# A change to a kernel

A Trainium2 kernel in raw Bass. Each change is traced through the code before it is run; then its result is given, and at the end why.

## The inputs

From the reference program:

~~~python
D_MODEL = 1024
BATCH = 1
SEQ = 256
DEPTH = 2
GRID_W = 64
CTX_LEN = 256
HEAD_DIM = 64
A_HEADS = 8
A_KV_HEADS = 2
B_HEADS = 8
NB_KH_MAX = 8
NB_KW = 16
C_HEADS = 16
C_KV_HEADS = 2
C_WINDOW = 128
Q_BLOCK = 128
D_FF = 2816
CONV_W = 3
ROPE_THETA = 10000.0
LN_EPS = 1e-5
RMS_EPS = 1e-6
NEG = -1e30
DN_ALPHA = (2 * DEPTH) ** 0.25
DN_BETA = (8 * DEPTH) ** -0.25
N_EVEN = (DEPTH + 1) // 2
N_ODD = DEPTH // 2
A_Q = A_HEADS * HEAD_DIM
A_KV = A_KV_HEADS * HEAD_DIM
B_W = B_HEADS * HEAD_DIM
EVEN_IN = A_Q + 2 * A_KV + 3 * B_W
EVEN_MIX = A_Q + B_W
C_Q = C_HEADS * HEAD_DIM
C_KV = C_KV_HEADS * HEAD_DIM
ODD_IN = C_Q + 2 * C_KV
ODD_MIX = C_Q
CHUNK = 64
EPS = 1e-6
MLA_HEADS = 6
MLA_Q_RANK = 256
MLA_KV_RANK = 128
MLA_NOPE = 64
MLA_ROPE = 32
MLA_V = 64
DIFF_HEADS = 6
DIFF_QK = 32
DIFF_V = 2 * DIFF_QK
CH_HEADS = 4
CH_HD = 64
CH_LEFT = 8
CH_BAND = (CH_LEFT + 1) * CHUNK
REL_MAX = 256
N_REL = REL_MAX + CHUNK
MLA_WIDTH = MLA_HEADS * MLA_V
DIFF_WIDTH = DIFF_HEADS * DIFF_V
def setup_inputs(seed=0):
    out = dict(first_inputs(seed))
    for name, value in second_inputs(seed + 1).items():
        if name != "x":
            out[name + "_2"] = value
    return out
def setup_inputs(seed=0):
    import zlib
    import numpy as np
    out = dict(_drawn_inputs(seed))
    spreads = {}
    factors = {'ev_q_gain': 8.0,
     'ev_k_gain': 8.0,
     'ev_rpb': 8.0,
     'od_sink': 8.0,
     'ffn_conv_b': 6.391,
     'attn_norm_2': 4.201,
     'mla_q_norm_2': 8.0,
     'mla_kv_norm_2': 6.359,
     'diff_norm_2': 32.078,
     'mla_out_norm_2': 23.999,
     'chunk_out_norm_2': 26.579,
     'ffn_norm_2': 7.429,
     'ffn_conv_b_2': 6.984,
     'final_norm_2': 26.992}
    for name, (base, spread) in spreads.items():
        noise = np.random.default_rng([zlib.crc32(name.encode()), seed]).standard_normal(out[name].shape)
        drawn = base * np.exp(spread * noise) if base else spread * noise
        out[name] = __import__('jax').numpy.asarray(drawn.astype(out[name].dtype))
    for name, factor in factors.items():
        out[name] = (out[name] * factor).astype(out[name].dtype)
    return out
~~~

## The kernel

This version passes the check below. Parts that the changes do not touch are left out, as marked.

~~~python
from contextlib import ExitStack
import numpy as np
import concourse.bass as bass
from concourse import mybir
F = mybir.dt.float32
R = mybir.dt.float32r
I32 = mybir.dt.int32
ALU = mybir.AluOpType
ACT = mybir.ActivationFunctionType
AX = mybir.AxisListType.X
ALPHA = float((2 * 2) ** 0.25)
NEG = -1e30
# ... lines 13 to 15 left out
LN_EPS, EPS = 1e-5, 1e-6
# ... lines 17 to 25 left out
    def up(self, *keys, by=1):
        self.n += by
        for key in keys:
            self.value[key] = self.n
        return self.sem, by
    def at(self, key):
        return self.sem, self.value.get(key, 1)
    def last(self):
        return self.sem, self.n
# ... lines 35 to 37 left out
    def wait_ge(self, sem, value):
        if self.seen.get(sem, 0) < value:
            self.seen[sem] = value
            self.engine.wait_ge(sem, value)
# ... lines 42 to 74 left out
def chunk_order():
# ... lines 76 to 86 left out
    for f in range(NT):
        o.append(("up0", f, CH, "split"))
        if 0 <= f - 2 < NSUM:
            o.append(("ada1", 8 + f - 2, CH, "sum"))
# ... lines 91 to 95 left out
    held = (0, 1, 2, 3, 4, 5, 9, 6, 7, 10, 8)
    o += [("down1", c, CH, "split") for c in held]
    for l in range(2):
# ... lines 99 to 104 left out
        o += [(f"fout{l}", c, CH, "split") for c in held]
# ... lines 106 to 109 left out
def _build(nc, T, ctx):
    def sb(name, shape, dt=F):
        return ctx.enter_context(nc.sbuf_tensor(name, shape, dt))
    X = sb("X", [128, 4, 1024])
# ... lines 114 to 138 left out
    psum = ctx.enter_context(nc.psum_tensor("ps", [128, 4096], F))
    ps = [psum[:, 512 * i:512 * i + 512] for i in range(8)]
    S = Signals(nc, ctx)
# ... lines 142 to 151 left out
    def vec(name, i=0, w=None):
# ... lines 153 to 155 left out
    def AR(off, *shape):
        n = int(np.prod(shape))
        v = arena[:, off:off + n]
        if len(shape) == 2:
            return v.rearrange("p (a b) -> p a b", a=shape[0])
        if len(shape) == 3:
            return v.rearrange("p (a b c) -> p a b c", a=shape[0], b=shape[1])
        if len(shape) == 4:
            return v.rearrange("p (a b c d) -> p a b c d", a=shape[0], b=shape[1], c=shape[2])
        return v
# ... lines 166 to 170 left out
    for j in range(len(ORDER)):
        if j not in SLOT:
            SLOT[j] = (j - sum(x < j for x in SLOT if SLOT[x] >= NRAW)) % NRAW
# ... lines 174 to 181 left out
    HELD = ("down1", "fout0", "fout1")
# ... lines 183 to 199 left out
        return [after(J[name, c + 1 if c >= nk2 - 3 else c])]
    def place_used(j):
        name = ORDER[j][0]
        if j not in HOME:
            return [(S.proj, ("use", TURNS[NTH[j] - NSPL]))] if NTH[j] >= NSPL else []
        return {"fin0": [(S.val, (("b2", 0), 10))], "fin1": [(S.val, (("b2", 1), 10))], "up0": [(S.val, ("ev", 23))],
# ... lines 206 to 211 stand in the diff
    turn = [0]
    def take_turn(key):
        turn[0] += 1
        SIDE[key] = "act" if turn[0] % 2 else "dve"
    def copied(key):
        return (S.ea if SIDE.get(key) == "act" else S.ev).at(key)
    col_n = [128]
    def cols(key, n):
        if len(key) == 3 and key[1] in ("max", "sum", "rc", "es"):
            c = 32 * ("max", "sum", "rc", "es").index(key[1]) + 4 * (key[2] % 8)
            return st[:, c:c + n]
        if key not in COLS:
            col_n[0] += n
            COLS[key] = (col_n[0] - n, col_n[0])
        return st[:, COLS[key][0]:COLS[key][1]]
    def low_done(j, half=1):
        return (S.lop if j in ON_POOL and (j, half) != (J["win0", 1], 1) else S.lo).at((j, half))
# ... lines 229 to 234 left out
    def raw_of(j):
        if SLOT[j] >= NRAW:
            return X[:, 2 * (SLOT[j] - NRAW):2 * (SLOT[j] - NRAW) + 2, :].rearrange("p a n -> p (a n)")
# ... lines 238 to 246 left out
    XH = AR(11264, 4, 1024)
    G = AR(15360, 2, 1024)
    LNG = AR(17408, 1024)
# ... lines 250 to 264 left out
        return up in ("fin0", "fin1") and 1 <= f < 20
# ... lines 266 to 276 left out
    KR = AR(4160, 256)
    VM = AR(4416, 2, 384)
    QD, KD, VD = AR(5184, 3, 256), AR(5952, 3, 256), AR(6720, 2, 384)
    QC, KC, VC = AR(7488, 2, 256), AR(8000, 2, 256), AR(8512, 2, 256)
    CB = AR(9024, 4, 256)
    DIST = AR(10048, 384)
    DT = AR(10432, 2, 384)
# ... lines 284 to 289 stand in the diff
    KY = AR(17664, 2, 32)
    Y = AR(0, 2, 256)
    def units_of(stage):
        units = []
        for h in range(0, 16, 2):
            b_, g = stage == "ev" and h >= 8, h % 8
            for t in (0, 1, 2) if stage == "ev" else t2:
# ... lines 297 to 304 left out
                for part in range(2):
                    tq = 128 * (t + part if ctx else t)
                    k0 = 256 if ctx else 256 * part
                    for r in range(2):
                        rows_ = slice(64 * r, 64 * r + 64)
                        s.append((r, slice(256 * part, 256 * part + 256), Q[rows_, tq:tq + 128], K[rows_, k0:k0 + 256]))
                for j in range(4):
                    tq = 128 * (t + j // 2 if ctx else t)
                    kt = 2 + j % 2 if ctx else j
                    v.append((slice(tq, tq + 128), [a[:, kt, c:c + 64] for a, c in V],
                              j == 0 or ctx and j == 2, j == 3 or ctx and j == 1))
                u = dict(s=s, v=v, bank=6 + h // 2 % 2, first=t == 0, t=t, h=h, kind="",
                         maps=[(r, slice(256 * p, 256 * p + 256)) for r in range(2) for p in range(2)] if ctx else
                         [(r, slice(0, 512)) for r in range(2)],
# ... lines 319 to 334 left out
    class Att2:
        n, lag = 11, 2
        tiles = (slice(0, 128), slice(128, 384))
# ... lines 338 to 348 left out
        def rows(self, i, m):
            r = 64 * (i % 2) + 32 * m if i < 6 else 64 * m
            return slice(r, r + (32 if i < 6 else 64))
# ... lines 352 to 368 left out
    def tensor_program(e, q):
# ... lines 370 to 374 left out
        def wait_bank(b):
            for signal, key in free[b]:
                q.wait_ge(*signal.at(key))
# ... lines 378 to 387 left out
        def mm3(out, A, B, first, last):
            e.matmul(out, A[0], B[0], start=first, stop=False)
            e.matmul(out, A[0], B[1], start=False, stop=False)
            return e.matmul(out, A[1], B[0], start=False, stop=last)
# ... lines 392 to 407 left out
        def ada_sums(j):
# ... lines 409 to 415 left out
            m.then_inc(*S.ada.up(("sums", j)))
            if j == 3:
                free[7] = [(S.vec, "sumrows")]
        def sums_finish():
# ... lines 420 to 422 left out
            m.then_inc(*S.adat.up("sums"))
            free[7] = [(S.mods, "sums")]
# ... lines 425 to 433 left out
        def features(key, tiles, ks, banks, wait):
            q.wait_ge(*S.cs.at("cs"))
            for k in ks:
# ... lines 437 to 440 left out
                for n_, t in enumerate(tiles):
                    m = e.transpose(ps[b][:, 128 * n_:128 * n_ + 128], XH[:, t, 128 * k:128 * k + 128], ident)
# ... lines 443 to 451 left out
        def tokens(name, i, key, tiles, xkey=None, turns=True, beside=lambda t, k: None):
            j = J[name, i]
            hv, lv = (v.rearrange("p (k n) -> p k n", k=8) for v in (hi_of(j), lo_of(j)))
            bs = {t: bank() for t in tiles}
            wait_chunk(j)
            def product(t, k):
                tk = slice(128 * t, 128 * t + 128)
                m = mm3(ps[bs[t]][:, 0:256], (xh[:, k, tk], xl[:, k, tk]), (hv[:, k, :], lv[:, k, :]), k == 0, k == 7)
# ... lines 460 to 480 left out
        def columns(name, i, n, key):
            j = J[name, i]
            hv, lv = (v.rearrange("p (k n) -> p k n", k=8) for v in (hi_of(j), lo_of(j)))
            wait_chunk(j)
            for f in range(2):
                b = bank()
                wait_bank(b)
                fs = slice(128 * f, 128 * f + 128)
                for k in range(8):
                    m = mm3(ps[b][:, 0:n], (hv[:, k, fs], lv[:, k, fs]), (xh[:, k, 0:n], xl[:, k, 0:n]), k == 0, k == 7)
# ... lines 491 to 494 left out
        def head_features(key, js, src, toks, wait, side=None):
# ... lines 496 to 508 left out
        def attention1(A, ready, fill=lambda i: None):
# ... lines 510 to 529 left out
            def values(i):
# ... lines 531 to 535 left out
                for j, (tk, v, first, last) in enumerate(u["v"]):
                    for m in range(2):
                        r = e.matmul(ps[b][64 * m:64 * m + 64, tk], v[m], A.PT[i % 2][:, m, 128 * j:128 * j + 128],
                                     start=first, stop=last)
                r.then_inc(*S.val.up((key, i)))
                if u["mix"] is not None:
                    free[b] = [(S.xl, (key, u["mix"]))]
            for i in range(A.n + A.lag + 1):
                if i < A.n:
                    scores(i)
                    fill(i)
                if 0 <= i - A.lag < A.n:
                    transposes(i - A.lag)
                if i > A.lag:
# ... lines 550 to 564 stand in the diff
                for at in xkeys(c)[1]:
                    q.wait_ge(*S.xh.at(at))
                    q.wait_ge(*S.xl.at(at))
            for c in range(nk2 - len(held)):
                ready(c)
                for t in (*range(1, ntile), 0) if c == 0 and nk2 == 4 else range(ntile):
                    for half in range(2):
                        if c == 0:
                            wait_bank(ROWS[t][half])
                        m = mms(t, c, half)
                m.then_inc(*S.proj.up(("use", J[name, c])))
            for t in range(ntile):
                for half in range(2):
                    if t == ntile - 1 and half:
# ... lines 579 to 585 stand in the diff
                        if keys:
                            m.then_inc(*S.proj.up(*keys))
                    free[ROWS[t][half]] = [(S.vec, ("taken", name, t, half))]
        def hidden(up, f, part, g, n, ks=range(8)):
            j, b = J[up, f], 2 * (f % 3) + part
            hv, lv = (v.rearrange("p (k n) -> p k n", k=8) for v in (hi_of(j), lo_of(j)))
            fs, tk = slice(128 * part, 128 * part + 128), slice(256 * g, 256 * g + n)
            for k in ks:
                m = mm3(ps[b][:, tk], (hv[:, k, fs], lv[:, k, fs]), (xh[:, k, tk], xl[:, k, tk]), k == 0, k == 7)
            return m
        def hidden_beside(up, f, part):
            j, b = J[up, f], 2 * (f % 3) + part
            hv, lv = (v.rearrange("p (k n) -> p k n", k=8) for v in (hi_of(j), lo_of(j)))
            fs = slice(128 * part, 128 * part + 128)
            both = ps[b][:, :].rearrange("p (s n) -> p s n", s=2)
            for k in range(8):
                if k < 7:
                    e.matmul(both, hv[:, k, fs], xx[:, :, k, 0:256], start=k == 0, stop=False)
                m = e.matmul(both[:, 1, :], lv[:, k, fs], xh[:, k, 0:256], start=False, stop=False)
            return e.matmul(both, hv[:, 7, fs], xx[:, :, 7, 0:256], start=False, stop=True)
# ... lines 606 to 608 left out
        def by_features(up, key, g, turn=lambda k: None):
# ... lines 610 to 619 left out
        def ffn(up, down, first, ngrp, ada_every=False):
# ... lines 621 to 646 left out
        def first_hidden(up, key, turn=lambda k: None):
# ... lines 648 to 650 left out
        def first(k, tiles=t4):
            j, half = J["ev_w_in", k // 4], k % 4 // 2
            hv, lv = (v.rearrange("p (k n) -> p k n", k=4)[:, k % 4, :] for v in (hi_of(j), lo_of(j)))
# ... lines 654 to 656 left out
            for t in tiles:
                tk = slice(128 * t, 128 * t + 128)
                m = mm3(ps[bs[t]][:, :], (xh[:, k, tk], xl[:, k, tk]), (hv, lv), k == 0, k == 7)
# ... lines 660 to 718 left out
        for key in [("vb0", 3), ("vb0", 2), ("kt", 1), ("kt", 0), ("qt", 3), ("qt", 2)]:
# ... lines 720 to 742 left out
        for part in range(2):
# ... lines 744 to 748 left out
        for part in range(2):
# ... lines 750 to 803 left out
        for l in range(2):
# ... lines 805 to 811 left out
            def first_rows(t, xs, bs):
                tk = slice(128 * t, 128 * t + 128)
                for x in xs:
                    j = J[win, x // 4]
                    hv, lv = (v.rearrange("p (k n) -> p k n", k=4) for v in (hi_of(j), lo_of(j)))
# ... lines 817 to 822 left out
                    m = mm3(ps[bs[t]][:, 0:416], (xh[:, x, tk], xl[:, x, tk]), (hv[:, x % 4, :], lv[:, x % 4, :]), x == 0, x == 7)
# ... lines 824 to 829 left out
            def part_tokens(i, part, w, bs, key, ks=range(4)):
                j = J[win, i]
                hv, lv = (v.rearrange("p (k n) -> p k n", k=4) for v in (hi_of(j), lo_of(j)))
# ... lines 833 to 835 left out
                for k in ks:
                    x = 4 * part + k
                    for t in t2:
                        tk = slice(128 * t, 128 * t + 128)
                        m = mm3(ps[bs[t]][:, 0:w], (xh[:, x, tk], xl[:, x, tk]), (hv[:, k, :], lv[:, k, :]), x == 0, x == 7)
# ... lines 841 to 845 left out
            def column(i, f):
                j, b = J[win, i], bank()
                hv, lv = (v.rearrange("p (k n) -> p k n", k=8) for v in (hi_of(j), lo_of(j)))
                fs = slice(128 * f, 128 * f + 128)
                wait_bank(b)
                for k in range(8):
                    q.wait_ge(*S.hi.at((j, k // 4)))
                    q.wait_ge(*low_done(j, k // 4))
                    m = mm3(ps[b][:, 0:256], (hv[:, k, fs], lv[:, k, fs]), (xh[:, k, 0:256], xl[:, k, 0:256]), k == 0, k == 7)
# ... lines 855 to 857 left out
            def chunk_values(t):
                j, b = J[win, 9], bank()
                hv, lv = (v.rearrange("p (k n) -> p k n", k=8) for v in (hi_of(j), lo_of(j)))
                tk = slice(128 * t, 128 * t + 128)
                wait_chunk(j)
                wait_bank(b)
                for k in range(8):
                    m = mm3(ps[b][:, 0:256], (xh[:, k, tk], xl[:, k, tk]), (hv[:, k, :], lv[:, k, :]), k == 0, k == 7)
# ... lines 866 to 886 left out
            def up_queries():
                j = J[f"uq{l}", 0]
                hv, lv = (v.rearrange("p (k n) -> p k n", k=2) for v in (hi_of(j), lo_of(j)))
# ... lines 890 to 901 left out
            def up_keys():
                j = J[f"ukv{l}", 0]
                hv, lv = hi_of(j), lo_of(j)
# ... lines 905 to 913 left out
            def up_values():
                j = J[f"ukv{l}", 0]
                hv, lv = hi_of(j), lo_of(j)
                for t, b in enumerate((4, 6)):
                    wait_bank(b)
                    tk = slice(256 + 128 * t, 384 + 128 * t)
# ... lines 920 to 992 left out
            def mean_square(name, blocks, b):
# ... lines 994 to 998 left out
                m.then_inc(*S.proj.up(("ms", name, l)))
                free[b] = [(S.vec, ("ms", name, l))]
            at = {"d": [(6, 7), (0, 1)], "m": [(6, 7), (0, 1)], "c": [(2, 3), (4, 5)]}
            def out(name, t, ks, first, last, c=None):
# ... lines 1003 to 1005 left out
                tk = slice(256 + 128 * t, 384 + 128 * t)
                for half in range(2):
                    ns = slice(512 * half, 512 * half + 512)
                    for k in ks:
                        j = J[f"wout{l}", k // 2]
                        hv, lv = (v.rearrange("p (k n) -> p k n", k=2)[:, k % 2, :] for v in (hi_of(j), lo_of(j)))
# ... lines 1012 to 1117 left out
    def copies_heads(copy, key, js, dst, ntok, scale=None, wait=()):
        for j in js:
            k = (key, j)
            copy(k, dst[:, j, 0:ntok], ps[BANK.get(k, 0)][:, 0:ntok], (S.tr, k), scale, wait)
# ... lines 1122 to 1125 left out
    QK.sort(key=lambda tile: tile[0])
# ... lines 1127 to 1151 left out
        prior = {("f", 0, 1): ("f", 0, 0), ("f1", 1): ("f1", 0)}.get(key)
        return (key, k - 4) if k >= 4 else (prior, k + 4) if prior else None
    def feature_scales(key, k):
        if key[0] in ("f", "f1"):
# ... lines 1156 to 1161 left out
    def scalar_program(e, q):
        def copy(key, dst, src, ready, scale=None, wait=()):
# ... lines 1164 to 1168 left out
            (e.mul(dst, src, scale) if scale else e.copy(dst, src)).then_inc(*S.ea.up(key))
# ... lines 1170 to 1187 left out
        def features(key, ks=range(8), wait=()):
            for k in ks:
# ... lines 1190 to 1194 left out
                if feature_kind(key) == "each":
                    e.mul(dst, src, s).then_inc(*S.xh.up((key, k)))
                    continue
                if by_act(key, k):
# ... lines 1199 to 1201 left out
                    e.activation(feature_slot(k), src, ACT.Identity, bias=s2, scale=s).then_inc(*S.act.up(("feat", key, k)))
                q.wait_ge(*(S.act if by_act(key, k) else S.vec).at(("feat", key, k)))
                e.copy(dst, feature_slot(k)).then_inc(*S.xh.up((key, k)))
        def qk(tile):
# ... lines 1206 to 1212 left out
            if norm:
                q.wait_ge(*S.ea.last())
                e.activation(y, x, ACT.Square).then_inc(*S.act.up(("sq", key)))
            if nh == 2:
                e.copy((VA if norm else VA1)[:, t, :], o[:, 128:256]).then_inc(*S.ea.up(("va" if norm else "ova", t)))
        def attention1(A, used, fill=lambda i: None, ahead=lambda i: None):
# ... lines 1219 to 1225 left out
            def softmax(i):
# ... lines 1227 to 1232 left out
                for n, (m, ks) in enumerate(u["maps"]):
                    e.activation(A.P[A.slot(i)][:, m, ks], A.scores(i)[:, m, ks], ACT.Exp, bias=mx[:, n:n + 1],
                                 scale=-1.0 if key == "od" or u["h"] >= 8 else 1.0, accum_out=sm[:, n:n + 1]).then_inc(
# ... lines 1236 to 1256 left out
        def out_rows(name, nk2, before=lambda c: None):
# ... lines 1258 to 1261 left out
        def layer_rows(l, which, t):
            q.wait_ge(*S.vec.at(("shift", l, which, t)))
            e.activation(XH[:, t, :], XH[:, t, :], ACT.Identity, bias=cols(("shift", l, which, t), 1),
                         scale=cols(("lnr", l, which, t), 1)).then_inc(*S.act.up(("xh", l, which, t)))
        def square(key, t, half, wait):
            hs = slice(512 * half, 512 * half + 512)
            q.wait_ge(*wait[0].at(wait[1]))
            e.activation(XH[:, t, hs], X[:, t, hs], ACT.Square, scale=1 / 32,
                         accum_out=cols((key, t, "s"), 2)[:, half:half + 1]).then_inc(*S.act.up(("sum", key, t, half)))
        def rms_half(key):
            q.wait_ge(*S.gps.at(("rs", key, 1)))
            for q_ in (2, 3):
                w = slice(256 * q_, 256 * q_ + 256)
                e.mul(XH[:, 1, w], X[:, 1, w], cols((key, 1, "r"), 1)).then_inc(*S.act.up(("xr", *key, 1, q_)))
        def rms_first(key):
            q.wait_ge(*S.gps.at(("rs", key, 0)))
            for half in range(2):
                hs = slice(512 * half, 512 * half + 512)
                e.mul(XH[:, 0, hs], X[:, 0, hs], cols((key, 0, "r"), 1)).then_inc(*S.act.up(("xr", *key, 0, half)))
        def first_tile(l):
# ... lines 1282 to 1291 left out
            square(("f", 0), 1, 1, (S.vec, ("taken", "fout0", 1, 1)))
# ... lines 1293 to 1302 left out
        def ada_products(c):
# ... lines 1304 to 1306 left out
            for k in range(8):
                e.mul(wv[:, k, :], wv[:, k, :], sil[:, k, 0:1]).then_inc(*S.act.up(("product", c)))
        def ffn(up, down, ngrp, conv=None, before_ring=(), wait=lambda f: (), ada_every=False):
# ... lines 1310 to 1326 left out
            for f in range(NT):
# ... lines 1328 to 1338 left out
                for part in range(2):
# ... lines 1340 to 1347 left out
                    e.activation(temp(up, f)[:, part, 0:n], ps[2 * (f % 3) + part][:, 0:n], ACT.Identity,
                                 bias=w[3], scale=w[1 if up[0] == "u" else 2]).then_inc(*S.act.up(("tap", up, f, part)))
# ... lines 1350 to 1394 left out
        e.mul(mr[:, 1, :, 0:16], mr[:, 1, :, 16:32], -1.0).then_inc(*S.act.up("table"))
# ... lines 1396 to 1423 left out
        def block1_ffn(l, ngrp):
            tiles = list(range(2 * ngrp))
            name = ("ev_w_out", "od_w_out")[l]
            ffn(f"up{l}", f"down{l}", ngrp, lambda i, col: vec("conv1", 176 * l + 44 * i + col, 1),
                [("use", J["od_w_out", 3])], lambda f: [(S.vec, ("taken", name, tiles[-1], 1))] if f == 0 else
# ... lines 1429 to 1434 left out
        for n, tiles in enumerate(QK1[0:5]):
# ... lines 1436 to 1438 left out
            if i is not None:
# ... lines 1440 to 1458 left out
        e.activation(XH[:, 1, 512:1024], XH[:, 1, 512:1024], ACT.Identity, bias=cols(("shift", 1, 0, 1), 1),
                     scale=cols(("lnr", 1, 0, 1), 1)).then_inc(*S.act.up(("xh", 1, 0, 1, 2), ("xh", 1, 0, 1, 3)))
        features(("f", 1, 0), wait=[(S.proj, ("od_w_out", 1, 1))])
        block1_ffn(1, 1)
        for half in range(2):
            square(("x1", 1), 0, half, (S.vec, ("row", 0, half)))
        for half in range(2):
            weights_half(J["win0", 1], half)
        rms_first(("x1", 1))
        for l in range(2):
            A, win = ATT2[l], f"win{l}"
            key = A.key
            def copy2(k, dst, ready=S.proj, scale=None):
                b, w = BANK.get(k, 0), dst.shape[-1]
                q.wait_ge(*ready.at(k))
                (e.mul(dst, ps[b][:, 0:w], scale) if scale else e.copy(dst, ps[b][:, 0:w])).then_inc(*S.ea.up(k))
            def high(xkey, k, src, gain):
                e.mul(xh[:, k, 256:512], src[:, 0:256], gain).then_inc(*S.xh.up((xkey, k)))
# ... lines 1477 to 1481 left out
            for t in t2:
                q.wait_ge(*(S.ev if t else S.ea).at(((win, 0), t)))
                for g, w in enumerate((slice(0, 256), slice(256, 384))):
                    e.activation(SW[:, t, w], CQ[:, t, w], ACT.Square, accum_out=l1[:, 2 * g + t:2 * g + t + 1]).then_inc(
                        *S.act.up(("lsq", l)))
            weights(after(J[win, 1]))
            copy2(((win, 2), 0), QD[:, 0, :], scale=-dsc)
            weights(after(J[win, 2]))
            copy2(((win, 3), 0), QD[:, 2, :], scale=-dsc)
# ... lines 1491 to 1505 left out
            def softmax(i):
                mx, sm = cols((key, "max", i), 4), cols((key, "sum", i), 4)
                if i >= 3:
                    q.wait_ge(*S.pt.at((key, i - 3, 0 if i - 3 < 6 else 1)))
                for m in range(2):
                    q.wait_ge(*S.vec.at((key, "max", i, m)))
                    for t, ks in enumerate(A.tiles):
                        c = 2 * m + t
                        e.activation(A.P(i)[:, m, ks], ps[m][:, ks], ACT.Exp, bias=mx[:, c:c + 1],
                                     scale=1.0 if A.kind(i) == "mla" else -1.0, accum_out=sm[:, c:c + 1]).then_inc(
                            *S.exp.up((key, i, m)))
            def mixed_high(i):
                k, b = A.block(i)
                if i >= 6:
                    q.wait_ge(*S.val.at((key, i)))
                    e.activation(SQ[:, i - 6, :], ps[b][:, 0:256], ACT.Square).then_inc(*S.act.up(("sq", l, i - 6)))
# ... lines 1522 to 1524 left out
                elif i % 2:
                    q.wait_ge(*S.val.at((key, i)))
                    if k >= 5:
                        q.wait_ge(*S.vec.at(("ms", "d", l, k - 2)))
                    e.activation(SQD[:, k % 2, :], ps[b][:, 0:256], ACT.Square).then_inc(*S.act.up(("sqd", l, k)))
# ... lines 1530 to 1533 left out
            def beside(i):
                if i == 2:
                    for g in (1, 2):
                        copy2(("uq", l, g), QN[:, g, :], scale=qsc)
# ... lines 1538 to 1548 left out
                elif i == 4:
                    copy2(((win, 7), 0), QC[:, 0, :], scale=-0.125)
# ... lines 1551 to 1556 left out
            for i in range(A.n + A.lag + 1):
# ... lines 1558 to 1563 left out
                if i == 2:
                    copy2(("uq", l, 0), QN[:, 0, :], scale=qsc)
# ... lines 1566 to 1575 left out
                weights(after(J[f"wout{l}", c]))
            for t in t2:
                for half in range(2):
                    square(("a", l), t, half, (S.vec, ("added", "c", l, t, half)))
            rms_half(("a", l))
            features(("b", l), wait=[(S.proj, ("use", J[win, 9]))])
            ffn(f"fin{l}", f"fout{l}", 1, lambda i, col: vec("conv2", 176 * l + 44 * i + col, 1),
# ... lines 1583 to 1592 stand in the diff
                return
            q.wait_ge(*ready[0].at(ready[1]))
            for signal, at in wait:
                q.wait_ge(*signal.at(at))
            if scale:
                e.tensor_scalar(dst, src, scale, None, ALU.mult).then_inc(*S.ev.up(key))
            else:
                e.tensor_copy(dst, src).then_inc(*S.ev.up(key))
        def weights(j):
            if j is None or j in ON_POOL:
# ... lines 1603 to 1637 left out
        def sum_rows():
            q.wait_ge(*S.ada.at(("sums", 3)))
            e.tensor_copy(adat[:, 1, :], ps[7][:, 0:256]).then_inc(*S.vec.up("sumrows"))
        def sum_mods():
# ... lines 1642 to 1644 left out
            q.wait_ge(*S.adat.at("sums"))
            for f in range(2):
                e.tensor_tensor(dst[:, f, :, :], src[:, f, :, :], b[:, f, :, :], ALU.add).then_inc(*S.mods.up("sums"))
# ... lines 1648 to 1656 left out
        def features(key, ks=range(8)):
# ... lines 1658 to 1670 left out
        def fold(n, l, g_scale, g_shift, ln, used, nv=2):
# ... lines 1672 to 1679 left out
            if ln is None:
# ... lines 1681 to 1710 left out
        def qk_rest():
            while unfinished:
                key, bank, t, nh, gain, dst, norm = unfinished.pop()
                x, y = qk_views(key, nh)
                if norm:
                    r = cols((key, "r"), nh)
                    q.wait_ge(*S.gps.at(("rs", key)))
# ... lines 1718 to 1729 left out
        def qk(tile):
            key, bank, t, nh, gain, dst, norm = tile
            x, y = qk_views(key, nh)
            if norm:
# ... lines 1734 to 1737 left out
                e.tensor_scalar(s, s, 1.0 / 64, EPS, ALU.mult, ALU.add).then_inc(*S.vec.up(("ms", key)))
            qk_rest()
            unfinished.append(tile)
        def row_stats(l, which, name, t, sides=(0, 1), wait=(), beside=lambda: None):
            bs, done = cols(("bn", l, which, t), 12), {}
            hs = [slice(0, 512), slice(512, 1024)]
            for signal, at in wait:
                q.wait_ge(*signal.at(at))
            for half in sides:
                q.wait_ge(*S.proj.at((name, t, half)))
                q.wait_ge(*S.gate.at((l, 2 if which == 0 else 5)))
                e.tensor_tensor(XH[:, t, hs[half]], ps[ROWS[t][half]][:, :], G[:, t // 2, hs[half]], ALU.mult).then_inc(
                    *S.vec.up(("taken", name, t, half)))
# ... lines 1751 to 1753 left out
            for half in sides:
                q.wait_ge(*done[half])
                e.scalar_tensor_tensor(XH[:, t, hs[half]], X[:, t, hs[half]], ALPHA, XH[:, t, hs[half]], ALU.mult,
                                       ALU.add).then_inc(*S.vec.up())
                done[half] = S.vec.last()
            for half in sides:
                q.wait_ge(*done[half])
                e.bn_stats(bs[:, 6 * half:6 * half + 6], XH[:, t, hs[half]]).then_inc(*S.vec.up())
# ... lines 1762 to 1767 left out
        def row_shift(l, which, t):
            q.wait_ge(*S.gps.at(("rs", "ln", l, which, t)))
# ... lines 1770 to 1772 left out
        def first_quarters(l, which, t):
            q.wait_ge(*S.gps.at(("rs", "ln", l, which, t)))
            for a in (0, 256):
                o = XH[:, t, a:a + 256]
# ... lines 1777 to 1780 left out
        def last_rows(l, which, t):
            q.wait_ge(*S.gps.at(("rs", "ln", l, which, t)))
            for half in range(2):
                o = XH[:, t, 512 * half:512 * half + 512]
                e.tensor_scalar(o, o, cols(("mv", l, which, t), 2)[:, 0:1], cols(("lnr", l, which, t), 1), ALU.subtract,
                                ALU.mult).then_inc(*S.vec.up(("xh", l, which, t, half)))
        def two_halves(l, which, name, key, wait=()):
# ... lines 1788 to 1808 left out
        def affine(l, which, t, halves=1):
# ... lines 1810 to 1814 left out
            for a in range(0, 1024, w):
                e.tensor_tensor(X[:, t, a:a + w], XH[:, t, a:a + w], LNG[:, a:a + w], ALU.mult).then_inc(*S.vec.up())
                yield
                q.wait_ge(*S.vec.last())
                e.tensor_tensor(X[:, t, a:a + w], X[:, t, a:a + w], LNB[:, a:a + w], ALU.add).then_inc(
                    *S.affine.up((l, which, t)))
                yield
        def affines(l, which, tiles, halves=1):
            for t in tiles:
                yield from affine(l, which, t, halves)
        def mean_row(key, t):
            s = cols((key, t, "s"), 2)
            for half in range(2):
                q.wait_ge(*S.act.at(("sum", key, t, half)))
            e.scalar_tensor_tensor(cols((key, t, "m"), 1), s[:, 0:1], EPS, s[:, 1:2], ALU.add, ALU.add).then_inc(
                *S.vec.up(("ms", key, t)))
        def rms_rows(key, t, w=1024):
            q.wait_ge(*S.gps.at(("rs", key, t)))
            step = 256 if t else w
            for a in range(0, w, step):
                e.tensor_scalar(XH[:, t, a:a + step], X[:, t, a:a + step], cols((key, t, "r"), 1), None, ALU.mult).then_inc(
                    *S.vec.up(("xr", *key, t, a // 256) if t else ("xr", *key, t)))
        def attention1(A, fill, ahead=lambda i: None):
# ... lines 1838 to 1866 left out
            def normalise(i):
                u = A.units[i]
                w = len(u["maps"])
                sm, rc = cols((key, "sum", i), w), cols((key, "rc", i), w)
# ... lines 1871 to 1881 left out
            def mixed_low(i):
                k = A.units[i]["mix"]
                if k is not None:
# ... lines 1885 to 1897 left out
        def out_rows(name, nk2, before=lambda c: None):
# ... lines 1899 to 1902 left out
        def ffn(up, down, ngrp, conv, others, ada_every=False, spare=None):
# ... lines 1904 to 2075 left out
        for n, tiles in enumerate(QK1[0:5]):
# ... lines 2077 to 2080 left out
            if i is not None:
# ... lines 2082 to 2108 left out
        def own_rows(t, sides=(0, 1)):
            q.wait_ge(*S.rows.at((1, 1)))
            q.wait_ge(*S.gps.at(("rs", "ln", 1, 1, t)))
            mean, rs, done = cols(("mv", 1, 1, t), 2)[:, 0:1], cols(("lnr", 1, 1, t), 1), {}
            hs = [slice(0, 512), slice(512, 1024)]
            for half in sides:
                e.scalar_tensor_tensor(X[:, t, hs[half]], XH[:, t, hs[half]], mean, LNG[:, hs[half]], ALU.subtract,
                                       ALU.mult).then_inc(*S.vec.up())
                done[half] = S.vec.last()
            for half in sides:
                q.wait_ge(*done[half])
                e.scalar_tensor_tensor(X[:, t, hs[half]], X[:, t, hs[half]], rs, LNB[:, hs[half]], ALU.mult,
# ... lines 2121 to 2134 left out
        mean_row(("x1", 1), 1)
        low_tile(0, range(7, 8))
        rms_rows(("x1", 1), 1, 512)
        for l in range(2):
            A, win = ATT2[l], f"win{l}"
            key = A.key
            def copy2(k, dst, ready=S.proj, scale=None):
                b, w = BANK.get(k, 0), dst.shape[-1]
                q.wait_ge(*ready.at(k))
                if scale:
                    e.tensor_scalar(dst, ps[b][:, 0:w], scale, None, ALU.mult).then_inc(*S.ev.up(k))
# ... lines 2146 to 2175 left out
            for g in range(2):
                e.tensor_scalar(l1[:, 2 * g:2 * g + 2], l1[:, 2 * g:2 * g + 2], 1.0 / (256, 128)[g], EPS, ALU.mult,
                                ALU.add).then_inc(*S.vec.up(("ms", "latent", l)))
            weights(after(J[win, 1]))
            copy2(((win, 2), 1), QD[:, 1, :], scale=-dsc)
            q.wait_ge(*S.gps.at(("rs", "latent", l)))
            for t in t2:
                for g, w in enumerate((slice(0, 256), slice(256, 384))):
# ... lines 2184 to 2214 left out
            def factors(i):
                sm, rc = cols((key, "sum", i), 4), cols((key, "rc", i), 4)
# ... lines 2217 to 2240 left out
            def mixed_low(i):
# ... lines 2242 to 2244 left out
                elif i % 2:
# ... lines 2246 to 2250 left out
                    e.tensor_scalar(s, s, f_ / 64, f_ * EPS, ALU.mult, ALU.add).then_inc(*S.vec.up(("ms", "d", l, k)))
            def scaled(i):
                k, b = A.block(i)
                if i < 6 and i % 2:
                    q.wait_ge(*S.gps.at(("rs", "d", l, k)))
# ... lines 2256 to 2261 left out
            def add_part(name, t, sides=(0, 1)):
                for half in sides:
                    x, p = X[:, t, 512 * half:512 * half + 512], ps[banks[name][t][half]][:, :]
# ... lines 2265 to 2267 left out
                    else:
                        q.wait_ge(*S.gps.at(("rs", name, l)))
# ... lines 2270 to 2272 left out
            def mean_square(name, n_, b):
                r = cols(("r" + name, l), 2)
                q.wait_ge(*S.proj.at(("ms", name, l)))
                e.tensor_scalar(r, ps[b][:, 0:2], 1.0 / n_, EPS, ALU.mult, ALU.add).then_inc(*S.vec.up(("ms", name, l)))
# ... lines 2277 to 2284 left out
            def beside(i):
# ... lines 2286 to 2297 left out
                elif i == 5:
                    copy2(((win, 7), 1), QC[:, 1, :], scale=-0.125)
# ... lines 2300 to 2347 left out
            mean_row(("a", l), 0)
            add_part("c", 1, (1,))
            rms_rows(("a", l), 0)
            mean_row(("a", l), 1)
# ... lines 2352 to 2354 left out
            def add_rows(t, sides=(0, 1)):
                name = f"fout{l}"
                for half in sides:
                    x = X[:, t, 512 * half:512 * half + 512]
                    q.wait_ge(*S.proj.at((name, t, half)))
                    e.tensor_tensor(x, x, ps[ROWS[t][half]][:, :], ALU.add).then_inc(*S.vec.up(("taken", name, t, half)))
            add_rows(0)
            if l == 0:
                mean_row(("f", 0), 0)
                add_rows(1, (0,))
                low_tile(1, range(4))
                add_rows(1, (1,))
                low_tile(1, range(4, 6))
                mean_row(("f", 0), 1)
                low_tile(1, range(6, 7))
                rms_rows(("f", 0), 1, 512)
                low_tile(1, range(7, 8))
# ... lines 2372 to 2389 stand in the diff
                return
            for half, a, b in halves(j):
                q.wait_ge(*S.hi.at((j, half)))
                e.tensor_tensor(lo_of(j)[:, a:b], raw_of(j)[:, a:b], hi_of(j)[:, a:b].bitcast(F),
                                ALU.subtract).then_inc(*S.lop.up((j, half)))
        def weights_half(j, half):
            _, a, b = halves(j)[half]
# ... lines 2397 to 2399 left out
        def rsqrt(key, out, in_, n, wait, times=1.0):
# ... lines 2401 to 2405 left out
        def load_rows(l, i, wait):
            for signal, at in wait:
                q.wait_ge(*signal.at(at))
            for n, row in ((0, LNG), (1, LNB)):
                e.dma_start(row, T["ln_rows"][2 * l + i, n:n + 1, :].partition_broadcast(128)).then_inc(
                    *S.rows.up((l, i), by=16))
        def layer_norm(l, which, t):
            rsqrt(("rs", "ln", l, which, t), cols(("lnr", l, which, t), 1), cols(("mv", l, which, t), 2)[:, 1:2], 1,
                  ("var", l, which, t))
        def rms(key, t):
            rsqrt(("rs", key, t), cols((key, t, "r"), 1), cols((key, t, "m"), 1), 1, ("ms", key, t))
# ... lines 2417 to 2430 left out
        def ada_sum(i):
# ... lines 2432 to 2437 left out
            q.wait_ge(*(S.ada.at(("sums", batch - 2)) if batch >= 2 else S.proj.at(("use", J["ev_w_out", 3]))))
            e.tensor_tensor(ADA_SUM[:, batch % 2, g, :], wv[:, 0, :], wv[:, 1, :], ALU.add).then_inc(
                *S.gps.up(("adasum", i)))
        def ffn(up, ngrp, beside=lambda f: None):
            n = 256 * ngrp
            for f in range(NT):
                if up == "up0" and f in (18, 20):
                    q.wait_ge(*S.ada.at(("sums", f // 2 - 7)))
# ... lines 2446 to 2452 left out
        for key, _, _, nh, _, _, _ in QK:
            rsqrt(("rs", key), cols((key, "r"), nh), cols((key, "s"), nh), nh, ("ms", key))
# ... lines 2455 to 2466 left out
        def block1_ffn(l, ngrp):
# ... lines 2468 to 2473 left out
            for t in range(2 * ngrp):
                layer_norm(l, 1, t)
                if l == 1 and t == 0:
                    m = cols((("x1", 1), 0, "m"), 1)
                    s = cols((("x1", 1), 0, "s"), 2)
                    q.wait_ge(*S.act.at(("sum", ("x1", 1), 0, 1)))
                    e.tensor_scalar(m, s[:, 0:1], s[:, 1:2], EPS, ALU.add, ALU.add).then_inc(*S.gps.up("m"))
                    q.wait_ge(*S.gps.at("m"))
                    e.tensor_tensor(cols((("x1", 1), 0, "r"), 1), m, minus_half[:, 0:1], ALU.pow).then_inc(
                        *S.gps.up(("rs", ("x1", 1), 0)))
# ... lines 2484 to 2496 left out
        for l in range(2):
# ... lines 2498 to 2504 left out
            rsqrt(("rs", "latent", l), cols(("l2", l), 4), cols(("l1", l), 4), 4, ("ms", "latent", l))
# ... lines 2506 to 2528 left out
            for i in range(A.n + A.lag + 1):
# ... lines 2530 to 2538 left out
                if 0 <= j < 6 and j % 2:
                    k = A.block(j)[0]
                    rsqrt(("rs", "d", l, k), cols(("rd", l, k), 4), cols(("sd", l, k), 4), 4, ("ms", "d", l, k))
# ... lines 2542 to 2548 left out
            for name in ("m", "c"):
                rsqrt(("rs", name, l), cols(("r" + name, l), 2), cols(("r" + name, l), 2), 2, ("ms", name, l))
# ... lines 2551 to 2554 left out
            if l == 1:
                e.dma_start(LNG, T["final_row"].partition_broadcast(128)).then_inc(*S.rows.up("final", by=16))
            for t in t2:
                rms(("f", l), t)
    def sync_program(e, q):
# ... lines 2560 to 2574 left out
        for j, (name, i, w, kind) in enumerate(ORDER):
            if PREVIOUS.get(j) is not None:
# ... lines 2577 to 2579 left out
                elif before[3] == "sum":
# ... lines 2581 to 2585 left out
            if j in (1, 3, 5, 7):
                two = slice(j - 1, j + 1)
                e.dma_start(XT[:, two, :], T["xT"][:, two, :]).then_inc(*S.xt[j // 2].up("xT", by=16))
            elif (name, i) == ("ev_w_in", 8):
                q.wait_ge(*S.ada.at((0, 6)))
                e.dma_start(X[:, 0:2, :], T["x"]).then_inc(*S.x.up("x", by=16))
                e.dma_start(X[:, 2:4, :], T["ctx"]).then_inc(*S.x.up("ctx", by=16))
# ... lines 2593 to 2610 left out
            elif (name, i) == ("down0", 3):
                q.wait_ge(*S.mods.at("sums"))
                gate_rows_out(1, 1)
            elif (name, i) == ("up1", 1):
                q.wait_ge(*S.val.at(("od", 15)))
                gate_rows_in(1, 2, 1)
            elif (name, i) == ("up1", 18):
                q.wait_ge(*S.prod.at(("up1", 11)))
                gate_rows_in(1, 5, 1)
            elif (name, i) in (("win0", 3), ("win1", 3)):
                l = int(name[3])
# ... lines 2622 to 2630 stand in the diff
        S.restart()
        turn[0] = 0
        tensor_program(engines[0], Waits(engines[0]))
        scalar_program(engines[1], Waits(engines[1]))
        vector_program(engines[2], Waits(engines[2]))
        gpsimd_program(engines[3], Waits(engines[3]))
        sync_program(engines[4], Waits(engines[4]))
# ... lines 2638 to 2692 left out
    half = 32
# ... lines 2694 to 2739 left out
~~~

## The check

Each version is built for the chip and then run in the instruction-level simulator with its race detector on. The run must end, and the outputs must be finite and agree with the reference within bounds. A version can fail by a data race, a semaphore race, a deadlock, NaN or inf, wrong values, a read of memory that it has not written, or a refusal by the build. The simulator fills memory that was never written with NaN and refuses most reads of bytes that still belong to an earlier tile.

## Change 1, to the kernel above

~~~diff
--- before.py
+++ after.py
@@ -206,6 +206,7 @@
                 "up1": [(S.val, ("od", 15))], "ev_w_out": [(S.val, ("ev", 23))], "od_w_out": [(S.val, ("od", 15))]}.get(name, [])
     ON_POOL = {J[k] for k in (("win0", 1), ("win0", 9), ("win1", 9), ("wout0", 2), ("wout1", 2), ("fin0", 1), ("fin1", 1))}
     ROWS = [[6, 7], [2, 3], [0, 1], [4, 5]]
+    LAST = 0
     def ada_bank(n):
         return 6 + n % 2
     BANK, SIDE, COLS = {}, {}, {}
@@ -284,6 +285,7 @@
     P2 = AR(11264, 3, 2, 384)
     PT2 = AR(13568, 2, 2, 384)
     CSQ = AR(15104, 256)
+    XG = AR(15360, 1024)
     SQ = AR(15360, 5, 256)
     SQD = AR(16640, 2, 256)
     ROT = AR(17408, 2, 2, 2, 32)
@@ -550,15 +552,16 @@
                     values(i - A.lag - 1)
         def out_rows(name, nk2, ntile, xkeys, between=lambda: None):
             held = (7, 9, 10, 8) if name in HELD else (nk2 - 2, nk2 - 1)
-            def mms(t, c, half):
+            def mms(t, c, half, a=0, n=512, alone=None):
                 j = J[name, c]
                 hv, lv = (v.rearrange("p (k n) -> p k n", k=2) for v in (hi_of(j), lo_of(j)))
                 oh, ol = xkeys(c)[0]
                 tk = slice(128 * t, 128 * t + 128)
-                ns = slice(512 * half, 512 * half + 512)
+                ns = slice(512 * half + a, 512 * half + a + n)
+                out = ps[ROWS[t][half]][:, a:a + n] if alone is None else ps[alone][:, 0:n]
                 for k in range(2):
-                    m = mm3(ps[ROWS[t][half]][:, 0:512], (oh[:, k, tk], ol[:, k, tk]), (hv[:, k, ns], lv[:, k, ns]),
-                            c == 0 and k == 0, c == held[-1] and k == 1)
+                    m = mm3(out, (oh[:, k, tk], ol[:, k, tk]), (hv[:, k, ns], lv[:, k, ns]),
+                            (c == 0 or alone is not None) and k == 0, c == held[-1] and k == 1)
                 return m
             def ready(c):
                 wait_chunk(J[name, c])
@@ -579,7 +582,12 @@
                         between()
                     for c in held:
                         ready(c)
-                        m = mms(t, c, half)
+                        if name == "fout1" and t == ntile - 1 and half and c == held[-1]:
+                            mms(t, c, half, 0, 256).then_inc(*S.proj.up((name, t, half, 0)))
+                            wait_bank(LAST)
+                            m = mms(t, c, half, 256, 256, LAST)
+                        else:
+                            m = mms(t, c, half)
                         keys = [(name, t, half)] if c == held[-1] else []
                         if t == ntile - 1 and half:
                             keys.append(("use", J[name, c]))
@@ -1583,10 +1591,20 @@
                 [("use", J[f"wout{l}", 3])], lambda f: [(S.tr, (("b", l), 7))] if f == 0 else ())
             for t in t2:
                 for half in range(2):
-                    if l or not t:
+                    if not t or l and not half:
                         square(("f", l), t, half, (S.vec, ("taken", f"fout{l}", t, half)))
             if l == 0:
                 rms_first(("f", l))
+        key = ("f", 1)
+        sums = (cols((key, 1, "s"), 2)[:, 1:2], cols((key, 1, "last"), 1))
+        for n in range(2):
+            a = 512 + 256 * n
+            q.wait_ge(*S.vec.at(("taken", "fout1", 1, 1, n)))
+            e.activation(XH[:, 1, a:a + 256], X[:, 1, a:a + 256], ACT.Square, scale=1 / 32, accum_out=sums[n]).then_inc(
+                *S.act.up(("sum", key, 1, 1, n)))
+        q.wait_ge(*S.vec.at(("gained", 0)))
+        q.wait_ge(*S.gps.at(("rs", key, 1)))
+        e.mul(XH[:, 1, 0:512], XG[:, 0:512], cols((key, 1, "r"), 1)).then_inc(*S.act.up(("out", 1, 0)))
     def vector_program(e, q):
         def copy(key, dst, src, ready, scale=None, wait=()):
             if SIDE.get(key, "dve") != "dve":
@@ -2372,18 +2390,39 @@
             else:
                 add_rows(1, (0,))
                 mean_row(("f", 1), 0)
-                add_rows(1, (1,))
         def final_rows(t, half):
             hs = slice(512 * half, 512 * half + 512)
             q.wait_ge(*S.rows.at("final"))
             q.wait_ge(*S.gps.at(("rs", ("f", 1), t)))
             e.scalar_tensor_tensor(XH[:, t, hs], X[:, t, hs], cols((("f", 1), t, "r"), 1), LNG[:, hs], ALU.mult,
                                    ALU.mult).then_inc(*S.vec.up(("out", t, half)))
+        def gained(a, b, n):
+            e.tensor_tensor(XG[:, a:b], X[:, 1, a:b], LNG[:, a:b], ALU.mult).then_inc(*S.vec.up(("gained", n)))
+        key = ("f", 1)
         for half in range(2):
             final_rows(0, half)
-        mean_row(("f", 1), 1)
-        for half in range(2):
-            final_rows(1, half)
+        gained(0, 512, 0)
+        q.wait_ge(*S.proj.at(("fout1", 1, 1, 0)))
+        e.tensor_tensor(X[:, 1, 512:1024], X[:, 1, 512:1024], ps[ROWS[1][1]], ALU.add).then_inc(
+            *S.vec.up(("taken", "fout1", 1, 1, 0)))
+        q.wait_ge(*S.vec.last())
+        q.wait_ge(*S.proj.at(("fout1", 1, 1)))
+        e.tensor_tensor(X[:, 1, 768:1024], X[:, 1, 768:1024], ps[LAST][:, 0:256], ALU.add).then_inc(
+            *S.vec.up(("taken", "fout1", 1, 1, 1)))
+        s = cols((key, 1, "s"), 2)
+        q.wait_ge(*S.act.at(("sum", key, 1, 0)))
+        q.wait_ge(*S.act.at(("sum", key, 1, 1, 0)))
+        part, last = cols((key, 1, "part"), 1), cols((key, 1, "last"), 1)
+        e.scalar_tensor_tensor(part, s[:, 0:1], EPS, s[:, 1:2], ALU.add, ALU.add).then_inc(*S.vec.up("part"))
+        gained(512, 768, 1)
+        gained(768, 1024, 2)
+        q.wait_ge(*S.vec.at("part"))
+        q.wait_ge(*S.act.at(("sum", key, 1, 1, 1)))
+        e.tensor_tensor(cols((key, 1, "m"), 1), part, last, ALU.add).then_inc(*S.vec.up(("ms", key, 1)))
+        q.wait_ge(*S.vec.at(("gained", 2)))
+        q.wait_ge(*S.gps.at(("rs", key, 1)))
+        e.tensor_scalar(XH[:, 1, 512:1024], XG[:, 512:1024], cols((key, 1, "r"), 1), None, ALU.mult).then_inc(
+            *S.vec.up(("out", 1, 1)))
     def gpsimd_program(e, q):
         def weights(j):
             if j is None or j not in ON_POOL:
@@ -2622,9 +2661,9 @@
                 q.wait_ge(*S.tr.at((("a", l, 1), 7)))
                 e.dma_start(CB[:, :, :], T["rel"][l]).then_inc(*S.rel.up(l, by=16))
         for t in t2:
-            for half in range(2):
+            for half in (range(2) if t == 0 else (1, 0)):
                 hs = slice(512 * half, 512 * half + 512)
-                q.wait_ge(*S.vec.at(("out", t, half)))
+                q.wait_ge(*(S.act if t > half else S.vec).at(("out", t, half)))
                 e.dma_start(T["out"][:, t, hs], XH[:, t, hs]).then_inc(*S.out.up((t, half), by=16))
         q.wait_ge(*S.out.last())
     for engines in ([Silent()] * 5, [nc.tensor, nc.scalar, nc.vector, nc.gpsimd, nc.sync]):
~~~

### Trace

1. The hunks in order:
   - `LAST = 0` names PSUM bank 0.
   - `XG = AR(15360, 1024)` is a view of arena columns 15360 to 16383, which also hold `G` and part of `SQ`.
   - `mms` gains `a, n, alone`, so it can write part of a bank or a separate bank.
   - For `fout1`, t=1, half=1, c=8, the product splits: 256 columns into bank 3 and 256 into bank 0, with a new proj key.
   - ScalarE: `square(("f",1),1,1)` becomes two 256-wide squares with sums in `s[:,1:2]` and `last`, and a final `mul` from `XG` follows.
   - VectorE: `add_rows(1,(1,))`, `mean_row` and `final_rows(1,·)` go. Two adds, three `gained` products, `part`, `m` and one scaling come in.
   - Sync: tile 1 goes out as half 1, then half 0 (on `S.act`).

2. Bank 0. `ROWS = [[6, 7], [2, 3], [0, 1], [4, 5]]`, so with ntile 2 the rows use banks 6, 7, 2, 3. `hidden` uses `2 * (f % 3) + part`; the last trip f=21 gives 0 and 1. Could bank 0 still be read by that trip? `wait_bank(LAST)` precedes its write. The lines that fill `free[0]` in `ffn` are left out. The four-tile case takes the same banks through `wait_bank(ROWS[t][half])`. The held chunk 10 needs f=20 and f=21, and its `ready(10)` waits on the products' `S.xh` and `S.xl` first. No open question appears in printed lines.

3. Split sums. `held = (7, 9, 10, 8)`. For c=8 the first call writes bank 3 columns 0:256 with start False, and its last matmul increments `("fout1",1,1,0)`. The second writes `ps[0][:, 0:256]` from weight columns `512+256` to 1024, with start at k=0 because `alone is not None`. Columns 256:512 of bank 3 lack chunk 8, which bank 0 holds. VectorE adds all of bank 3 to X[512:1024], then bank 0 to X[768:1024], so the sum is complete. The Trainium skill's PSUM page allows a synchronised read of a partial sum, and bank 3 gets no more writes once that signal fires. TensorE then writes bank 0, a different bank, so there is no collision.

4. Keys. `free[3]` names `("taken","fout1",1,1)`, which no longer goes up; `at` returns 1 for it, and no later `fout1` row uses bank 3. Changed condition `not t or l and not half`: l=0 gives t=0 only, as before; l=1 gives (0,0), (0,1), (1,0). Thus `("sum",("f",1),1,0)` still goes up, and the new squares raise `(…,1,1,0)` and `(…,1,1,1)`. `("ms",("f",1),1)` is raised by the final add and met by `rms(("f", l), t)`. No cycle: ScalarE waits taken 0, taken 1, gained 0, then rs; VectorE issues both adds and gained 0 before it waits for the later sums.

5. Columns. `cols((key,1,"part"),1)` and `"last"` add two columns to `st`. `key[1]` is the integer 1, so they fall to the allocator. The width of `st` is left out.

6. `XG` first write. `gained(0, 512, 0)` comes after `final_rows(0, ·)`, which waits rows `final` and gps `("rs",("f",1),0)`. That gps step waits for vec `("ms",("f",1),0)`, a count above the one of `add_rows(1,(0,))`, so X[:,1,0:512] has landed and LNG holds the final row. Earlier `SQ` readers on TensorE precede the `fout1` matmuls already waited for. Whether the gated products lie in this range is in left-out lines.

7. ScalarE's own end. Square n=0 waits taken 0 and reads X[512:768]; VectorE's second add writes X[768:1024], which is disjoint. Square n=1 waits taken 1. The `mul` into XH[:,1,0:512] waits rs, which follows all sums, so the earlier square's write there is done. VectorE's write to XH[:,1,512:1024] follows the wait on `("sum",key,1,1,1)`. Sync takes `out(1,1)` from vec and `out(1,0)` from act by `t > half`, matching the two raisers.

8. VectorE order. Let the first add raise vec to v. The queue then runs:
   - wait vec v, wait proj, second add writes X[:,1,768:1024], raising vec to v+1;
   - wait act `(sum,1,0)`, wait act `(sum,1,1,0)`;
   - `part`: v+2;
   - `gained(512, 768, 1)`: v+3, reads X[512:768];
   - `gained(768, 1024, 2)`: v+4, reads X[768:1024];
   - wait vec v+2, wait act `(sum,1,1,1)`, then `m`: v+5.

   Is the read of X[512:768] ordered? The wait for v came after the first add, so yes.

9. Is the read of X[768:1024] in `gained(768, 1024, 2)` ordered after the second add? The needed wait is vec ≥ v+1, or something that implies it. The wait on act `(sum,1,1,0)` implies only that ScalarE saw `("taken","fout1",1,1,0)`, which is v. Square n=1, the one that needs v+1, raises `(sum,1,1,1)`, and that is waited for only after the `gained` calls. `q.wait_ge(*S.vec.at("part"))` asks for v+2, also after. The proj and gps waits come before the second add. Nothing links the write to the read.

10. Does same-queue order close it? The Trainium skill's Vector engine page says the DRAIN does not make a same-engine read-after-write safe without a semaphore. It also reports that one intervening op removed the stale read in measurements; here `part` and `gained(512, 768, 1)` intervene. That is a timing observation on silicon, not an ordering by a signal. The passing code orders such pairs explicitly: `own_rows` waits `done[half]` even with the other half's op between, and `affine` waits `S.vec.last()`. The change itself waits `S.vec.last()` between its adds, `"part"` across two intervening ops, and `("gained", 2)` before the scaling. So the pair from step 9 lacks the edge a race detector looks for.

11. Remaining operands. ScalarE and VectorE read PSUM or SBUF legally; each VectorE op has at most one PSUM tensor input. The scaling waits `("gained", 2)` and rs before reading XG[512:1024].

12. Weighing: values, banks, keys and the outgoing order trace through. The unordered access is the read of X[:,1,768:1024] by the third `gained` after the second add on VectorE, present on every schedule. The forecast is a report by the race detector; a pass would need intervening ops on the same engine to count as order.

Verdict before the run: it fails with a data race (chance of passing: 14 in 100).

### Result

The version failed with a data race.

~~~text
RaceCondition: Single-core race (core 0)
READ(X) without proper synchronization with prior op WRITE(X) which is DVE instruction #1982, but this READ is only synchronized with DVE instructions through #1981.
Prior Instruction I-17038 : DVE TensorTensor wait:S[s_proj]>=387 out=[dt.float32@X_set+1792:[[4096, 128], [1, 256]]] in=[dt.float32@X_set+1792:[[4096, 128], [1, 256]], dt.float32@ps_set:[[4096, 128], [1, 256]]] op=AluOpType.add  update:S[s_vec]++1
Current Instruction I-17043 : DVE TensorTensor out=[dt.float32@arena_set+16128:[[19456, 128], [1, 256]]] in=[dt.float32@X_set+1792:[[4096, 128], [1, 256]], dt.float32@arena_set+18176:[[19456, 128], [1, 256]]] op=AluOpType.mult  update:S[s_vec]++1
~~~

## Trying a fix

Step 9 found this fault. DVE instruction #1982 (I-17038) is the second add, which writes `X[:, 1, 768:1024]`; the reader I-17043 is `gained(768, 1024, 2)`. The reader's wait reaches only #1981, the first add. It needs the count of `("taken", "fout1", 1, 1, 1)`.

~~~diff
--- before.py
+++ after.py
@@ -2416,4 +2416,5 @@
         e.scalar_tensor_tensor(part, s[:, 0:1], EPS, s[:, 1:2], ALU.add, ALU.add).then_inc(*S.vec.up("part"))
         gained(512, 768, 1)
+        q.wait_ge(*S.vec.at(("taken", "fout1", 1, 1, 1)))
         gained(768, 1024, 2)
         q.wait_ge(*S.vec.at("part"))
~~~

The new wait asks for the second add's own `S.vec` count, already issued on the same queue, so it orders the read and cannot close a cycle. No count or column is added. The later pairs already wait on `part`, `("gained", 2)` and the sums. What remains is a second fault hidden behind the first, such as use of bank 0 or of the arena columns under `XG` in left-out lines; that risk looks small. Chance of passing: 88 in 100.

The patched version passed the check.

The pass confirms that this pair lacked only the one wait, and that the check finds no second fault behind it. The patched version was not run on a chip. The patch cures the fault: the count it waits for is raised by the add that wrote the columns. It gives up no part of the change, only the freedom of the third product to start before that add completes; `gained(512, 768, 1)` stays ahead of the wait.

## Why change 1 failed

The rule, from the message, is that program order on VectorE is not synchronisation, even with other operations between; a read needs a wait that covers its writer, or an explicit drain between the two. Before the change, the tile's last reads of `X` in `final_rows` waited for `("rs", ("f", 1), 1)`, which comes after both sums and so after the add. The products no longer need that scale, so they lost its cover.

On a chip the harm is unclear. The Trainium skill's Vector engine page says the DRAIN does not make such a read safe, but also that one intervening DVE op removed the stale read in its measurements; here `part` and `gained(512, 768, 1)` stand between. Not run on a chip.

The trace in hindsight. Steps 8 to 10 decided it, and they hold: step 8 counted the increments, step 9 found the exact pair, and step 10 weighed the skill page's intervening-op measurement without letting it close the hazard. Step 1 is loose: `G` has 2048 columns, and only its first half lies under `XG`. Steps 2, 5 and 6 rested partly on left-out lines: the readers of bank 0, the width of `st`, and the earlier users of the arena columns under `XG`. The patched version keeps all three unchanged, so its pass settles them for the check.

To carry over. When a VectorE operation reads what an earlier VectorE operation wrote, check that a wait before the read covers the writer, or that an explicit drain stands between, even if other operations stand between. Where the write has been split, a wait passed through another engine may reach only the first part.
